# A change to a kernel

A Trainium2 kernel in Tile. Each change is traced through the code before it is run; then its result is given, and at the end why.

## The inputs

From the reference program:

~~~python
D_MODEL = 2048
BATCH = 1
SEQ = 256
DEPTH = 1
DEC_BATCH = 8
DEC_SEQ = 4
PAST_LEN = 2048
PAGE_SIZE = 128
D_MIX = D_MODEL
D_CONV = D_MIX // 2
N_CONV_HEADS = 4
D_POOL = D_MIX - D_CONV
N_POOL_GROUPS = 4
POOL_GROUP_W = D_POOL // N_POOL_GROUPS
POOL_WINDOWS = (2, 4, 8, 16)
POOL_MAX = 16
CONV_W = 31
D_FF = 4 * D_MODEL
D_IN = 2 * D_CONV + D_POOL
EPS = 1e-6
kernel_name = "hymba_style_conformer_conv_multiscale_pool_decoder_step"
_drawn_inputs = setup_inputs
def setup_inputs(seed: int = 0) -> dict:
    key = jax.random.key(seed)
    ks = jax.random.split(key, 20)
    n = jax.random.normal
    f32 = jnp.float32
    return {
        "x_prompt": n(ks[0], (BATCH, SEQ, D_MODEL), f32),
        "x_sample": n(ks[1], (DEC_BATCH, DEC_SEQ, D_MODEL), f32),
        "state_conv": 0.5 * n(ks[2], (DEPTH, DEC_BATCH, CONV_W - 1, D_CONV), f32),
        "state_pool": n(ks[3], (DEPTH, DEC_BATCH, POOL_MAX - 1, D_POOL), f32),
        "norm1_g": 1.0 + 0.02 * n(ks[4], (DEPTH, D_MODEL), f32),
        "w_in": n(ks[5], (DEPTH, D_MODEL, D_IN), f32) * D_MODEL ** -0.5,
        "b_in": 0.02 * n(ks[6], (DEPTH, D_IN), f32),
        "conv_w": n(ks[7], (DEPTH, CONV_W, D_CONV), f32) * CONV_W ** -0.5,
        "conv_b": 0.02 * n(ks[8], (DEPTH, D_CONV), f32),
        "ln_g": 1.0 + 0.02 * n(ks[9], (DEPTH, D_CONV), f32),
        "ln_b": 0.02 * n(ks[10], (DEPTH, D_CONV), f32),
        "pool_w": n(ks[11], (DEPTH, N_POOL_GROUPS, POOL_GROUP_W, POOL_GROUP_W), f32) * POOL_GROUP_W ** -0.5,
        "pool_scale": 1.0 + 0.1 * n(ks[12], (DEPTH, D_POOL), f32),
        "w_out": n(ks[13], (DEPTH, D_MIX, D_MODEL), f32) * D_MIX ** -0.5,
        "norm2_g": 1.0 + 0.02 * n(ks[14], (DEPTH, D_MODEL), f32),
        "w_ff1": n(ks[15], (DEPTH, D_MODEL, D_FF), f32) * D_MODEL ** -0.5,
        "w_ff2": n(ks[16], (DEPTH, D_FF, D_MODEL), f32) * D_FF ** -0.5,
        "norm_f": 1.0 + 0.02 * n(ks[17], (D_MODEL,), f32),
    }
def setup_inputs(seed=0):
    import zlib
    import numpy as np
    out = dict(_drawn_inputs(seed))
    spreads = {}
    factors = {'conv_b': 3.792, 'ln_g': 6.448, 'ln_b': 7.948, 'norm2_g': 3.435, 'norm_f': 2.812}
    for name, (base, spread) in spreads.items():
        noise = np.random.default_rng([zlib.crc32(name.encode()), seed]).standard_normal(out[name].shape)
        drawn = base * np.exp(spread * noise) if base else spread * noise
        out[name] = __import__('jax').numpy.asarray(drawn.astype(out[name].dtype))
    for name, factor in factors.items():
        out[name] = (out[name] * factor).astype(out[name].dtype)
    return out
~~~

## The kernel

This version passes the check below.

~~~python
import itertools
from contextlib import ExitStack, contextmanager, nullcontext
import concourse.bass as bass
import concourse.tile as tile
from concourse import mybir
from concourse._compat import with_exitstack
from concourse.masks import make_identity
F32 = mybir.dt.float32
F32R = mybir.dt.float32r
AF = mybir.ActivationFunctionType
ALU = mybir.AluOpType
AX = mybir.AxisListType
PSUM = bass.MemoryType.PSUM
P = 128
D = 2048
SEQ = 256
NB, NS = 8, 4
T = SEQ + NB * NS
TB = T // 3
DC = DP = 1024
DFF = 8192
CW = 31
CH = CW - 1
PH = 15
POOL_MAX = 16
EPS = 1e-6
KT = D // P
N8 = DC // P
WINDOWS = (2, 4, 8, 16)
FCH = 2048
US = CH + NS
UO = CH + SEQ
UL = UO + NB * US
ZS = PH + NS
ZO = PH + SEQ
ZL = ZO + NB * ZS
LATER = 1000000
GROUPS = (3, 2, 1, 0)
SEQUENCE = [(_s[0], int(_s[1])) for _s in "c0 c1 c2 c3 c4 p3 c5 p2 P3 c6 p1 P2 p0 P1 c7 P0".split()]
def weight_blocks():
    yield "pool_w", 0, (0, P)
    for kind, i in SEQUENCE:
        if kind != "P":
            cols = (i * P, DC + i * P) if kind == "c" else (2 * DC + 2 * i * P, 2 * DC + (2 * i + 1) * P)
            for r in range(0, D, 1024):
                yield "w_in", r, cols
    for r in (DC, 0):
        for c in range(0, D, 256):
            yield "w_out", r, (c, c + P)
    for ch in range(0, DFF, FCH):
        for c in range(ch, ch + FCH, 256):
            for r in range(0, D, 1024):
                yield "w_ff1", r, (c, c + P)
        for c in range(0, D, 256):
            for r in range(ch, ch + FCH, 1024):
                yield "w_ff2", r, (c, c + P)
TURN = "110100" * 4 + "01" * 6 + "1100" * 3
WAYS = {"c2": "GVGV", "c3": "GDGG", "c4": "GDGD", "p3": "GDDG", "c5": "GDGD", "c": "GGGV", "p": "GVVG", "w0": "VV", "w": "GG", "ff": "VV"}
VEC = (("norm1_g", 16), ("b_in", 24), ("conv_b", 8), ("ln_g", 8), ("ln_b", 8), ("pool_scale", 8), ("norm2_g", 16), ("norm_f", 16))
OFF, NV = {}, 0
for _k, _n in VEC:
    OFF[_k] = NV
    NV += _n
NG = VEC[0][1]
CWO = NV
NV += N8 * CW
@with_exitstack
def trunk_kernel(ctx: ExitStack, tc: tile.TileContext, io):
    nc = tc.nc
    const = ctx.enter_context(tc.tile_pool(name="const", bufs=1))
    rowp = ctx.enter_context(tc.tile_pool(name="rowp", bufs=2))
    wraw = ctx.enter_context(tc.tile_pool(name="wraw", bufs=6))
    wspl = ctx.enter_context(tc.tile_pool(name="wspl", bufs=5))
    actp = ctx.enter_context(tc.tile_pool(name="actp", bufs=8))
    tmpp = ctx.enter_context(tc.tile_pool(name="tmpp", bufs=8))
    prdp = ctx.enter_context(tc.tile_pool(name="prdp", bufs=2))
    acc = ctx.enter_context(tc.tile_pool(name="acc", bufs=2, space=PSUM))
    cvp = ctx.enter_context(tc.tile_pool(name="cvp", bufs=2, space=PSUM))
    msp = ctx.enter_context(tc.tile_pool(name="msp", bufs=1, space=PSUM))
    seen = {}
    def nm(s):
        seen[s] = seen.get(s, 0) + 1
        return f"{s}{seen[s]}"
    @contextmanager
    def later(by=LATER):
        tc.cur_priority += by
        yield
        tc.cur_priority -= by
    def row(name):
        return rowp.tile([P, T], F32, name=nm(name), tag="row")
    def rows(t):
        return t[:, 1:3, :], t[:, 0:4:3, :]
    def act2(name, **kw):
        return rows(actp.tile([P, 4, T], F32R, name=nm(name), **(kw or {"tag": "act"})))
    def tmp(name, n=T, tag="tmp", bufs=2):
        return tmpp.tile([P, n], F32, name=nm(name), tag=tag, bufs=bufs)
    def ms(name):
        return msp.tile([P, 2, 512], F32, name=nm(name), tag="ms")
    def f32(t):
        return t.bitcast(F32)
    def both(r):
        return r[:, None, :T].to_broadcast([P, 2, T])
    def windows(ap, n):
        (step, parts), (far, groups), (near, size) = ap.ap
        return bass.AP(ap.tensor, ap.offset, [[step, parts], [far, groups], [near, size - n + 1], [near, n]])
    def samples(ap, n):
        return ap.rearrange("p (b t) -> p b t", t=n)
    vec = const.tile([P, NV], F32, name="vec")
    xT = const.tile([P, KT, T], F32, name="xT")
    u_all = const.tile([P, N8, UL], F32, name="u_all")
    zp = ctx.enter_context(tc.tile_pool(name="zp", bufs=1))
    z_all = zp.tile([P, N8, ZL], F32, name="z_all", tag="z")
    def v(key, j):
        return vec[:, OFF[key] + j : OFF[key] + j + 1]
    def raw_tile():
        return wraw.tile([P, 4, 256], F32, name=nm("wr"), tag="wr")
    blocks = iter(range(5, io["w"].shape[0]))
    def load():
        src, raw = io["w"][next(blocks)], []
        for h in range(2):
            raw.append((raw_tile(), src[:, 4 * h : 4 * h + 4, :]))
            nc.sync.dma_start(*raw[-1])
        return raw
    def load_pool(g):
        raw, src = raw_tile(), io["w"][0]
        nc.sync.dma_start(raw[:, 0:2, :], src[:, 2 * g : 2 * g + 2, :])
        return raw
    raws = []
    def by_pair(t):
        return t[:].rearrange("p (i k) c -> p i k c", i=2)
    def first_weights(k, queue, blocks):
        src = io["w"][1 + k // 8 : 4 + k // 8 : 2].rearrange("b p k c -> p b k c")
        queue.dma_start(raws[k // 2][:, blocks], src[:, blocks, k % 8 : k % 8 + 2, :])
    def first_load(k):
        raws.append(by_pair(raw_tile()))
        nc.sync.dma_start(xT[:, k : k + 2, :], io["xT"][:, k : k + 2, :])
        if k:
            first_weights(k, nc.sync, slice(0, 2))
        else:
            first_weights(k, nc.scalar, slice(0, 1))
            first_weights(k, nc.sync, slice(1, 2))
    nc.sync.dma_start(vec[:, 0:NG], io["vec"][:, 0:NG])
    for k in range(0, 12, 2):
        first_load(k)
    ones = const.tile([P, P], F32, name="ones")
    nc.vector.memset(ones, 1.0 / DC)
    few = const.tile([P, 1], F32, name="few")
    def load_table(func, src):
        return nc.scalar.activation(few[: src.shape[0], :], src, func)
    load_table(AF.Sqrt, ones[:, 0:1])
    warm = ms("warm")
    for j in range(9):
        nc.tensor.matmul(warm[:, 0, 0:P], ones, ones, start=True, stop=True)
    ident = const.tile([TB, TB], F32, name="ident", padded_shape=[TB, TB + 40])
    make_identity(nc, ident)
    rcnt = const.tile([P, 2 * POOL_MAX - 3], F32, name="rcnt")
    for w in WINDOWS:
        for t in range(w - 1):
            nc.gpsimd.memset(rcnt[:, w - 2 + t : w - 1 + t], w / (t + 1))
    nc.gpsimd.memset(u_all[:, :, 0:CH], 0.0)
    means = const.tile([P, P], F32R, name="means")
    nc.vector.tensor_scalar(means, ones, DC / D, None, op0=ALU.mult)
    cst = const.tile([P, 32], F32, name="cst")
    eps, mean_d = cst[:, 0:1], cst[:, 1:2]
    nc.vector.memset(eps, EPS)
    nc.vector.memset(mean_d, 1.0 / D)
    def inverse_root(mean, root, y, out):
        nc.vector.reciprocal(y, root)
        nc.vector.scalar_tensor_tensor(out=root, in0=mean, scalar=EPS, in1=y, op0=ALU.add, op1=ALU.mult)
        nc.vector.scalar_tensor_tensor(out=root, in0=root, scalar=-0.5, in1=y, op0=ALU.mult, op1=ALU.mult)
        nc.vector.scalar_tensor_tensor(out=out, in0=root, scalar=1.5, in1=y, op0=ALU.add, op1=ALU.mult)
    def rsqrt_sums(parts, scale, after=None):
        pq = ms("pt")
        pt = pq[:, 0, :]
        for n, t in enumerate(parts):
            for j in range(3):
                last = mm(pt[:TB, j : j + 1], t[:, j * TB : (j + 1) * TB], ones[:, 0:1], start=n + j == 0, stop=n == len(parts) - 1 and j == 2)
        st = const.tile([TB, 12], F32, name=nm("st"))
        s = [st[:, 3 * j : 3 * j + 3] for j in range(4)]
        nc.vector.tensor_scalar(s[0], pt[:TB, 0:3], scale * DC, EPS, op0=ALU.mult, op1=ALU.add)
        nc.scalar.activation(s[1], s[0], AF.Sqrt)
        if after is not None:
            load_table(after, s[1][:, 0:1])
        nc.vector.reciprocal(s[2], s[1])
        nc.vector.tensor_tensor(s[3], s[2], s[2], op=ALU.mult)
        nc.vector.scalar_tensor_tensor(out=s[3], in0=s[3], scalar=-0.5, in1=s[0], op0=ALU.mult, op1=ALU.mult)
        nc.vector.scalar_tensor_tensor(out=s[2], in0=s[3], scalar=1.5, in1=s[2], op0=ALU.add, op1=ALU.mult)
        return s[2], pq[:, 1, :T], last
    def spread(sums):
        s, pr, _ = sums
        for j in range(3):
            last = mm(pr[:, j * TB : (j + 1) * TB], s[:, j : j + 1].to_broadcast([TB, P]), ident, start=j == 0, stop=j == 2)
        return pr, last
    turns = {}
    def split_part(raw, src, hi, lo, way):
        nc.scalar.copy(hi, raw)
        if way == "D":
            nc.scalar.activation(lo, f32(hi), AF.Copy, scale=-1.0)
            nc.gpsimd.dma_start(lo, src, accum_op=ALU.add)
        elif way == "V":
            nc.vector.tensor_tensor(lo, raw, f32(hi), op=ALU.subtract)
        else:
            for j in range(0, raw.shape[1], 2):
                nc.gpsimd.tensor_tensor(lo[:, j : j + 2, :], raw[:, j : j + 2, :], f32(hi[:, j : j + 2, :]), op=ALU.subtract)
    def spl():
        return [wspl.tile([P, 4, 256], F32R, name=nm("w" + part), tag="w" + part) for part in ("hi", "lo")]
    def columns(hi, lo, k, m):
        return hi[:, k, m * P : (m + 1) * P], lo[:, k, m * P : (m + 1) * P]
    def split(halves, stage="ff"):
        parts = []
        for raw, src in halves:
            turns[stage] = turns.get(stage, -1) + 1
            parts.append(spl())
            ways = WAYS.get(stage) or WAYS[stage[0]]
            split_part(raw, src, *parts[-1], ways[turns[stage] % len(ways)])
        return lambda k, m: columns(*parts[k // 4], k % 4, m)
    chain = []
    def mm(*args, **kw):
        with tc.issue_after(chain[-1]) if chain else nullcontext():
            last = nc.tensor.matmul(*args, **kw)
        if chain:
            chain[0] = last.ins
        return last
    def gemm(banks, rhs, m_outer=False, between={}, classes="", by_part=False):
        n = len(rhs)
        gets = ready.pop(0)
        todo, begins = [], {}
        if by_part:
            for k in range(0, n, 2):
                sets = [range(len(banks))] if k else [range(2), range(2, len(banks))]
                for last, ms_ in enumerate(sets, 1 - len(sets)):
                    for part, (w, x) in enumerate(((0, 0), (1, 0), (0, 1))):
                        if last == 0:
                            begins[len(todo)] = (k, None, k + 1)[part]
                        todo += [(k + (1 - d if x else d), m, w, x) for m in ms_ for d in range(2)]
        else:
            pairs = [(k, m) for k in range(0, n, 2) for m in range(len(banks))]
            if m_outer:
                pairs.sort(key=lambda km: km[1])
            for k, m in pairs:
                if m == 0:
                    begins[len(todo)] = k
                todo += [(k + d, m, w, x) for d, w, x in ((0, 0, 0), (1, 0, 0), (0, 1, 0), (1, 1, 0), (1, 0, 1), (0, 0, 1))]
        head = todo[: len(classes)]
        for j, c in enumerate(classes):
            todo[j] = next(p for p in head if (p[0] + p[3]) % 2 == int(c))
            head.remove(todo[j])
        ends = {m: [f(j for j, p in enumerate(todo) if p[1] == m) for f in (min, max)] for m in range(len(banks))}
        ahead = None
        for j, (k, m, w, x) in enumerate(todo):
            if begins.get(j) in between:
                ahead = between[begins[j]]()
            with tc.issue_after(ahead.ins) if ahead is not None and not chain else nullcontext():
                last = mm(banks[m][:, :T], gets[k // 8](k % 8, m)[w], rhs[k][x], start=j == ends[m][0], stop=j == ends[m][1])
        ready.extend(itertools.islice(weights, 1))
        return last.ins
    def bank2():
        return acc.tile([P, 2, 512], F32, name=nm("ac"), tag="ac")
    def each(bk):
        return [bk[:, m, :] for m in range(2)]
    def halves(x2):
        return [(x2[0][:, m, :], x2[1][:, m, :]) for m in range(2)]
    hx, firsts = [], []
    def first_split(k0):
        firsts.append([by_pair(t) for t in spl()])
        raw, hi, lo = raws[k0 // 2], *firsts[k0 // 2]
        blocks = [slice(i, i + 1) for i in range(2)] if k0 < 4 else [slice(0, 2)]
        hx.extend(halves(act2("hx")))
        nc.scalar.copy(hi[:, blocks[0]], raw[:, blocks[0]])
        for k in range(k0, k0 + 2):
            if k == 0:
                nc.vector.tensor_scalar(hx[k][0], xT[:, k, :], v("norm1_g", k), None, op0=ALU.mult)
            else:
                nc.scalar.activation(hx[k][0], xT[:, k, :], AF.Copy, scale=v("norm1_g", k))
        for b in blocks[1:]:
            nc.scalar.copy(hi[:, b], raw[:, b])
        for b in blocks:
            nc.vector.tensor_tensor(lo[:, b], raw[:, b], f32(hi[:, b]), op=ALU.subtract)
        for k in (k0 + 1, k0):
            hh, hl = hx[k]
            nc.vector.scalar_tensor_tensor(out=hl, in0=xT[:, k, :], scalar=v("norm1_g", k), in1=f32(hh), op0=ALU.mult, op1=ALU.subtract)
    for k in range(0, KT, 2):
        if k >= 12:
            first_load(k)
        first_split(k)
    nc.sync.dma_start(vec[:, NG:NV], io["vec"][:, NG:NV])
    korder = [2 * g + m for g in GROUPS for m in range(2)]
    def pool_weights(g):
        raw, (hi, lo) = load_pool(g), spl()
        split_part(raw[:, 0:2, :], None, hi[:, 0:2, :], lo[:, 0:2, :], "V")
        return lambda k, m: columns(hi, lo, k, m)
    def weight_groups():
        yield [lambda k, m, h=h: [t[:, m // 2, k % 2, m % 2 * P : (m % 2 + 1) * P] for t in firsts[4 * h + k // 2]] for h in range(2)]
        for kind, i in SEQUENCE[2:]:
            yield [pool_weights(i)] if kind == "P" else [split(load(), f"{kind}{i}") for _ in range(2)]
        for j in range(8):
            get = split(load(), f"w{j}")
            yield [lambda k, m, get=get: get(korder[k], m)]
        for _ in range(8):
            yield [split(load())]
        for _ in range(2 * DFF // 256):
            yield [split(load()) for _ in range(2)]
    weights = weight_groups()
    ready = [next(weights)]
    scratch = z_all[:].rearrange("p k t -> p (k t)")[:, 0 : 5 * 2 * T].rearrange("p (n k t) -> p n k t", n=5, t=T)
    tot = [scratch[:, 0], scratch[:, 1]]
    def squares():
        nc.scalar.copy(scratch[:, :, :, 0:1], f32(firsts[2][0])[:, 1, 1, 0:10].rearrange("p (n k t) -> p n k t", n=5, t=1))
        for q in range(8):
            xq = xT[:, 2 * q : 2 * q + 2, :]
            a = q // 4
            dst = scratch[:, 2 + q % 3] if q % 4 else tot[a]
            nc.scalar.activation(dst, xq, AF.Square)
            if q % 4:
                nc.vector.tensor_tensor(tot[a], tot[a], dst, op=ALU.add)
        nc.vector.tensor_tensor(tot[0], tot[0], tot[1], op=ALU.add)
        nc.vector.tensor_tensor(tot[0][:, 0, :], tot[0][:, 0, :], tot[0][:, 1, :], op=ALU.add)
        return [tot[0][:, 0, :]]
    rb = row("rb")
    cs, pcs = [], []
    sum_c = tmpp.tile([P, 2, T], F32, name="sum_c", tag="ag2", bufs=2)
    def history(i):
        nc.sync.dma_start(u_all[:, i, UO:UL], io["hist_c"][:, i, :])
    def conv_products(i, **kw):
        history(i)
        banks = each(bank2())
        gemm(banks, hx, **kw)
        return banks
    def conv_pair(i, banks):
        up = u_all[:, i, 0:UO]
        us = samples(u_all[:, i, UO:UL], US)
        ta, gate = [b[:, :T] for b in banks]
        for b in (gate, ta):
            nc.vector.tensor_tensor(b, b, rb, op=ALU.mult)
        tg = tmpp.tile([P, 2, T], F32, name=nm("tg"), tag="ag", bufs=2)[:, 0, :]
        nc.scalar.activation(tg, gate, AF.Sigmoid, bias=v("b_in", 8 + i))
        for out, a, b in ((up[:, CH:UO], ta[:, :SEQ], tg[:, :SEQ]), (us[:, :, CH:US], samples(ta[:, SEQ:T], NS), samples(tg[:, SEQ:T], NS))):
            nc.vector.scalar_tensor_tensor(out=out, in0=a, scalar=v("b_in", i), in1=b, op0=ALU.add, op1=ALU.mult)
        if i % 2 == 0:
            cs.append(actp.tile([P, 2, T], F32, name=nm("c"), tag="c", bufs=4))
        c = cs[i // 2][:, i % 2, :]
        with later():
            if i % 2 == 0:
                pcs.append(cvp.tile([P, 2, SEQ], F32, name=nm("pc"), tag="cv"))
            pc = pcs[i // 2][:, i % 2, :]
            cwv = vec[:, CWO + i * CW : CWO + (i + 1) * CW]
            nc.scalar.activation(pc, up[:, 0:SEQ], AF.Identity, bias=v("conv_b", i), scale=cwv[:, 0:1])
            for w in range(1, CW):
                dst = pc if w < CW - 1 else c[:, 0:SEQ]
                nc.vector.scalar_tensor_tensor(out=dst, in0=up[:, w : w + SEQ], scalar=cwv[:, w : w + 1], in1=pc, op0=ALU.mult, op1=ALU.add)
            prd = prdp.tile([P, NB, NS, CW + 1], F32, name=nm("prd"), tag="prd")
            nc.scalar.activation(prd[:, :, :, CW], ones[:, 0 : NB * NS].rearrange("p (b t) -> p b t", t=NS), AF.Identity, bias=v("conv_b", i), scale=0.0)
            nc.gpsimd.tensor_tensor(prd[:, :, :, 0:CW], windows(us, CW), cwv[:, None, None, :].to_broadcast([P, NB, NS, CW]), op=ALU.mult)
            cso = c[:, SEQ:T]
            nc.vector.tensor_reduce(samples(cso, NS), prd, axis=AX.X, op=ALU.add)
            if i % 2 and 1 < i < N8 - 1:
                for m in range(2):
                    nc.gpsimd.tensor_tensor(sum_c[:, m, :], (cs[0] if i == 3 else sum_c)[:, m, :], cs[i // 2][:, m, :], op=ALU.add)
            if i == N8 - 2:
                for part in (sum_c[:, 1, :], c):
                    nc.gpsimd.tensor_tensor(sum_c[:, 0, :], sum_c[:, 0, :], part, op=ALU.add)
    dd = {}
    def pool_group(g):
        nc.sync.dma_start(z_all[:, 2 * g : 2 * g + 2, ZO:ZL], io["hist_p"][:, 2 * g : 2 * g + 2, :])
        bk = bank2()
        gemm(each(bk), hx)
        z = z_all[:, 2 * g : 2 * g + 2, :]
        tz = tmpp.tile([P, 2, T], F32, name=nm("tz"), tag="ag", bufs=2)
        nc.vector.tensor_tensor(tz, bk[:, :, :T], both(rb), op=ALU.mult)
        for m in range(2):
            b_in = v("b_in", 16 + 2 * g + m)
            nc.scalar.activation(z[:, m, PH:ZO], tz[:, m, 0:SEQ], AF.Identity, bias=b_in)
            nc.scalar.activation(samples(z[:, m, ZO:ZL], ZS)[:, :, PH:ZS], samples(tz[:, m, SEQ:T], NS), AF.Identity, bias=b_in)
        s, w = z, 1
        while w < WINDOWS[g]:
            s2 = tmpp.tile([P, 2, ZL], F32, name=nm("s"), tag="s", bufs=2)
            for m in range(2):
                nc.gpsimd.tensor_tensor(s2[:, m, 2 * w - 1 :], s[:, m, 2 * w - 1 :], s[:, m, w - 1 : ZL - w], op=ALU.add)
            s, w = s2, 2 * w
        d = tmpp.tile([P, 2, T], F32, name=nm("d"), tag="ag2", bufs=2)
        first_sums = s[:, :, PH : PH + w - 1]
        nc.gpsimd.tensor_tensor(first_sums, first_sums, rcnt[:, None, w - 2 : 2 * w - 3].to_broadcast([P, 2, w - 1]), op=ALU.mult)
        nc.vector.scalar_tensor_tensor(out=d[:, :, 0:SEQ], in0=s[:, :, PH:ZO], scalar=1.0 / w, in1=z[:, :, PH:ZO], op0=ALU.mult, op1=ALU.subtract)
        news = [x[:, :, ZO:ZL].rearrange("p m (b t) -> p m b t", t=ZS)[:, :, :, PH:] for x in (s, z)]
        nc.gpsimd.tensor_scalar(news[0], news[0], 1.0 / w, None, op0=ALU.mult)
        nc.gpsimd.tensor_tensor(d[:, :, SEQ:T].rearrange("p m (b t) -> p m b t", t=NS), news[0], news[1], op=ALU.subtract)
        dh, dl = act2("dx", tag="p", bufs=4)
        nc.scalar.copy(dh, d)
        nc.vector.tensor_tensor(dl, d, f32(dh), op=ALU.subtract)
        dd[g] = dh, dl
    mixp = {}
    def pool_products(g):
        bk = ms("pp")
        gemm(each(bk), halves(dd[g]))
        for m, (mh, ml) in enumerate(halves(dd[g])):
            i = 2 * g + m
            nc.scalar.activation(mh, bk[:, m, :T], AF.Copy, scale=v("pool_scale", i))
            nc.vector.scalar_tensor_tensor(out=ml, in0=bk[:, m, :T], scalar=v("pool_scale", i), in1=f32(mh), op0=ALU.mult, op1=ALU.subtract)
            mixp[i] = (mh, ml)
    for i in range(2):
        history(i)
    diag = []
    pair0 = each(bank2())
    pair1 = [cvp.tile([P, 512], F32, name=nm("ac"), tag="cv") for m in range(2)]
    def first_sums():
        diag.append(rsqrt_sums(squares(), 1.0 / D, AF.Sigmoid))
        return diag[0][2]
    def first_rows():
        pr, last = spread(diag[0])
        nc.scalar.copy(rb, pr)
        return last
    chain.append(gemm(pair0 + pair1, hx, between={15: first_sums}, classes="01" * 18 + TURN, by_part=True))
    third = conv_products(2, between={2: first_rows}, classes="01" * 9 + TURN)
    nc.gpsimd.memset(z_all[:, :, 0:PH], 0.0)
    conv_pair(0, pair0)
    conv_pair(1, pair1)
    conv_pair(2, third)
    for kind, i in SEQUENCE[3:]:
        if (kind, i) == ("P", 1):
            chain.clear()
        if kind == "c":
            conv_pair(i, conv_products(i, classes=TURN if i == 5 else ""))
        elif kind == "p":
            pool_group(i)
        else:
            pool_products(i)
    load_table(AF.Sqrt, f32(mixp[1][0])[:, 0:1])
    with later(2 * LATER):
        nc.sync.dma_start(io["u_out"], u_all[:, :, UO - CH : UL])
        nc.sync.dma_start(io["z_out"], z_all[:, :, ZO - PH : ZL])
    norm = {}
    def ln_mean():
        norm["mean"] = ms("pmean")[:, 0, :T]
        mm(norm["mean"], ones, sum_c[:, 0, :], start=True, stop=False)
        return mm(norm["mean"], ones, cs[-1][:, 1, :], start=False, stop=True)
    def ln_sums():
        ssc = None
        for c in cs:
            nc.vector.tensor_tensor(c, c, norm["mean"][:, None, :].to_broadcast([P, 2, T]), op=ALU.subtract)
            q = tmpp.tile([P, 2, T], F32, name=nm("q2"), tag="ag" if ssc is None else "ag2", bufs=2)
            nc.scalar.activation(q, c, AF.Square)
            if ssc is None:
                ssc = q
            else:
                nc.vector.tensor_tensor(ssc, ssc, q, op=ALU.add)
        nc.vector.tensor_tensor(ssc[:, 0, :], ssc[:, 0, :], ssc[:, 1, :], op=ALU.add)
        norm["sums"] = rsqrt_sums([ssc[:, 0, :]], 1.0 / DC, AF.Silu)
        return norm["sums"][2]
    def ln_rows():
        norm["rows"], last = spread(norm["sums"])
        return last
    BETWEEN = {5: {4: ln_mean}, 6: {6: ln_sums}, 7: {2: ln_rows}}
    behind = nullcontext()
    for g in range(8):
        bk = bank2()
        with behind:
            last = gemm(each(bk), [mixp[k] for k in korder], between=BETWEEN.get(g, {}), classes=TURN if g == 2 else "")
        behind = tc.issue_after(last) if g > 3 else nullcontext()
        x2 = xT[:, 2 * g : 2 * g + 2, :]
        nc.vector.tensor_tensor(x2, x2, bk[:, :, :T], op=ALU.add)
    mixc = []
    for j, c in enumerate(cs):
        n = tmpp.tile([P, 2, T], F32, name=nm("n"), tag="ag", bufs=2)
        nc.vector.tensor_tensor(n, c, norm["rows"][:, None, :].to_broadcast([P, 2, T]), op=ALU.mult)
        for m in range(2):
            i = 2 * j + m
            nc.scalar.activation(n[:, m, :], n[:, m, :], AF.Silu, bias=v("ln_b", i), scale=v("ln_g", i))
        mh, ml = act2("mx")
        nc.scalar.copy(mh, n)
        nc.vector.tensor_tensor(ml, n, f32(mh), op=ALU.subtract)
        mixc += halves((mh, ml))
    x1 = []
    ss2 = row("ss2")
    last = None
    for g in range(8):
        bk = bank2()
        last = gemm(each(bk), mixc, classes=TURN if g == 2 else "")
        x2 = xT[:, 2 * g : 2 * g + 2, :]
        nc.vector.tensor_tensor(x2, x2, bk[:, :, :T], op=ALU.add)
        if g < 4:
            a2 = halves(act2("ax", tag="p", bufs=4))
        elif g < 6:
            if g == 4:
                ax45 = zp.tile([P, N8 * ZL], F32R, name="ax45", tag="z")
                ax45 = ax45[:, 32 : 32 + 8 * T].rearrange("p (g r t) -> p g r t", g=2, r=4)
            a2 = halves(rows(ax45[:, g - 4]))
        else:
            a2 = []
            for m in range(2):
                t2 = actp.tile([P, 2, T], F32R, name=nm("ax"), tag="c", bufs=4)
                a2.append((t2[:, 1 - m, :], t2[:, m, :]))
        for m, (ah, al) in enumerate(a2):
            k = 2 * g + m
            xk = xT[:, k, :]
            nc.scalar.activation(ah, xk, AF.Copy, scale=v("norm2_g", k))
            nc.vector.scalar_tensor_tensor(out=al, in0=xk, scalar=v("norm2_g", k), in1=f32(ah), op0=ALU.mult, op1=ALU.subtract)
            x1.append((ah, al))
            if k == 0:
                nc.scalar.activation(ss2, xk, AF.Square)
            else:
                q2 = tmp("q")
                nc.scalar.activation(q2, xk, AF.Square)
                nc.gpsimd.tensor_tensor(ss2, ss2, q2, op=ALU.add)
    rows2 = []
    def second_rows():
        hl = actp.tile([P, 4, T], F32R, name="hl", tag="act")
        hi, lo = hl[:, 1, :], hl[:, 0, :]
        nc.scalar.copy(hi, ss2)
        nc.vector.tensor_tensor(lo, ss2, f32(hi), op=ALU.subtract)
        bk, r2 = ms("mean2"), row("r2")
        mean, root = bk[:, 0, :T], bk[:, 1, :T]
        mm(mean, means, hi, start=True, stop=False)
        last = mm(mean, means, lo, start=False, stop=True)
        nc.scalar.activation(root, mean, AF.Sqrt, bias=eps)
        inverse_root(mean, root, r2, r2)
        rows2.append(r2)
        return last
    for ch in range(DFF // FCH):
        fx, done = [], []
        for g in range(FCH // 256):
            bk = bank2()
            gemm(each(bk), x1, between={2: second_rows} if ch == 0 and g == 1 else {}, classes="01" * 6 + TURN if ch == 0 and g == 1 else "")
            if ch == 0 and g == 2:
                chain.clear()
            done.append(bk)
            if ch or g:
                for bk in done:
                    t = tmpp.tile([P, 2, T], F32, name=nm("t"), tag="ag", bufs=2)
                    nc.vector.scalar_tensor_tensor(out=t, in0=bk[:, :, :T], scalar=0.0, in1=both(rows2[0]), op0=ALU.max, op1=ALU.mult)
                    f = tmpp.tile([P, 2, T], F32, name=nm("f"), tag="ag2", bufs=2)
                    nc.scalar.activation(f, t, AF.Square)
                    fh, fl = act2("fx")
                    nc.scalar.copy(fh, f)
                    nc.vector.tensor_tensor(fl, f, f32(fh), op=ALU.subtract)
                    fx += halves((fh, fl))
                done = []
        last = ch == DFF // FCH - 1
        for g in range(8):
            bk = bank2()
            banks = each(bk)
            if last and g == 7:
                banks[1] = bank2()[:, 1, :]
            gemm(banks, fx, m_outer=last and g == 7)
            for m in range(2):
                k = 2 * g + m
                xk = xT[:, k, :]
                if last:
                    nc.vector.tensor_tensor(xk, xk, banks[m][:, :T], op=ALU.add)
                    if k == 0:
                        ssf = row("ssf")
                        nc.scalar.activation(ssf, xk, AF.Square)
                    else:
                        qf = tmp("q")
                        nc.scalar.activation(qf, xk, AF.Square)
                        if k < KT - 1:
                            nc.vector.tensor_tensor(ssf, ssf, qf, op=ALU.add)
                    nc.scalar.activation(xk, xk, AF.Copy, scale=v("norm_f", k))
                elif m:
                    x2 = xT[:, 2 * g : 2 * g + 2, :]
                    nc.vector.tensor_tensor(x2, x2, bk[:, :, :T], op=ALU.add)
    ends, again = ms("ends"), cvp.tile([P, 512], F32, name="again", tag="cv")[:, :T]
    sums_f, rows_f = ends[:TB, 0, 0:3], ends[:, 1, :T]
    idle = cvp.tile([P, 512], F32, name="idle", tag="cv")
    for n, (part, busy) in enumerate(((ssf, 3), (qf, 4))):
        for j in range(3):
            last = nc.tensor.matmul(sums_f[:, j : j + 1], part[:, j * TB : (j + 1) * TB], mean_d[:, 0:1], start=n + j == 0, stop=n == 1 and j == 2)
        with tc.issue_after(last.ins):
            for j in range(busy):
                nc.tensor.matmul(idle[:, 0:P], ones, ones, start=True, stop=True)
    root, first, s_f = [cst[:TB, 2 + 3 * j : 5 + 3 * j] for j in range(3)]
    nc.scalar.activation(root, sums_f, AF.Sqrt, bias=eps[:TB, :])
    inverse_root(sums_f, root, first, s_f)
    for spread_f in (rows_f, again):
        for j in range(3):
            nc.tensor.matmul(spread_f[:, j * TB : (j + 1) * TB], s_f[:, j : j + 1].to_broadcast([TB, P]), ident, start=j == 0, stop=j == 2)
    rf = row("rf")
    queues = (nc.sync, nc.scalar)
    def finish(eng, r, pieces):
        for j, (k0, n) in enumerate(pieces):
            xk = xT[:, k0 : k0 + n, :]
            eng.tensor_tensor(xk, xk, r[:, None, :].to_broadcast([P, n, T]), op=ALU.mult)
            queues[j % 2].dma_start(io["yT"][:, k0 : k0 + n, :], xk)
    finish(nc.vector, rows_f, ((0, 1), (1, 1), (2, 2), (4, 2), (6, 3), (9, 3)))
    nc.scalar.copy(rf, again)
    finish(nc.gpsimd, rf, [(k, 1) for k in range(12, KT)])
def kernel(**inputs):
    import numpy as np
    import concourse.bacc as _bacc
    import concourse.tile as _tile
    from concourse import mybir as _mybir
    from concourse.bass_utils import run_bass_kernel_spmd as _run
    a = {k: np.asarray(x) for k, x in inputs.items()}
    def cols(x):
        return x.reshape(-1, P).T
    def history(x, room):
        h = x.shape[1]
        x = np.pad(x, ((0, 0), (0, NS), (0, 0))).reshape(NB, room, N8, P)
        return x.transpose(3, 2, 0, 1).reshape(P, N8, NB * room)
    def block(name, row, cols):
        w = a[name].reshape(-1, a[name].shape[-1])[row : row + 1024]
        w = np.concatenate([w[:, c : c + P] for c in cols], axis=1)
        return w.reshape(8, P, 256).transpose(1, 0, 2)
    conv_w = a["conv_w"][0].reshape(CW, N8, P).transpose(2, 1, 0).reshape(P, N8 * CW)
    x = np.concatenate([a["x_prompt"].reshape(SEQ, D), a["x_sample"].reshape(NB * NS, D)])
    arrays = {
        "vec": np.concatenate([cols(a[k].reshape(-1)) for k, _ in VEC] + [conv_w], axis=1),
        "xT": x.T.reshape(KT, P, T).transpose(1, 0, 2),
        "hist_c": history(a["state_conv"][0], US),
        "hist_p": history(a["state_pool"][0], ZS),
        "w": np.stack([block(*b) for b in weight_blocks()]),
    }
    arrays = {f"in_{k}": np.ascontiguousarray(x) for k, x in arrays.items()}
    outs = {"yT": (P, KT, T), "u_out": (P, N8, UL - UO + CH), "z_out": (P, N8, ZL - ZO + PH)}
    nc = _bacc.Bacc("TRN2", target_bir_lowering=False, num_devices=1)
    io = {k[3:]: nc.dram_tensor(k, x.shape, _mybir.dt.from_np(x.dtype), kind="ExternalInput").ap() for k, x in arrays.items()}
    for k, shape in outs.items():
        io[k] = nc.dram_tensor(f"out_{k}", shape, F32, kind="ExternalOutput").ap()
    with _tile.TileContext(nc, schedule_with_timeline_sim=True) as tc:
        trunk_kernel(tc, io)
    r = _run(nc, [arrays], core_ids=[0]).results[0]
    y = r["out_yT"].transpose(1, 0, 2).reshape(D, T).T
    def state(x, h):
        x = x.transpose(2, 1, 0).reshape(-1, N8 * P)
        return x[None, None, :h], x[h:].reshape(1, NB, h + NS, N8 * P)[:, :, NS:]
    cp, cs = state(r["out_u_out"], CH)
    pp, ps = state(r["out_z_out"], PH)
    return tuple(np.ascontiguousarray(o) for o in (y[:SEQ].reshape(1, SEQ, D), y[SEQ:].reshape(NB, NS, D), cp, pp, cs, ps))
~~~

## The check

Each version is built for the chip and then run in the instruction-level simulator with its race detector on. The run must end, and the outputs must be finite and agree with the reference within bounds. A version can fail by a data race, a semaphore race, a deadlock, NaN or inf, wrong values, a read of memory that it has not written, or a refusal by the build. The simulator fills memory that was never written with NaN and refuses most reads of bytes that still belong to an earlier tile. Tile gives a tile its slot at its first write; tiles of one tag take their slots in the order in which the code first writes them, while other ready work may be reordered; a deadlock over slots is found when the kernel is built. The race detector takes semaphore waits and drains, with what follows from them, as order. Queue order serves between TensorE's matmuls and transposes, except in the row-tile case below; on another engine it does not order a compute instruction's write after an earlier compute instruction's read, whatever the distance. It also counts as data races, when nothing orders them, two engines on one PSUM bank and 32-partition quadrant, reads included; two matmuls from different row tiles of one tiling mode into one bank and quadrant; and two Pool instructions in which different Q7 cores both read or both write the same 16 partitions, the cores being counted from each operand's start partition. A wait on an engine's compute instruction covers its earlier compute instructions. Most reads of SBUF or PSUM bytes last written under another tensor's name are refused, padding included.

## Change 1, to the kernel above

~~~diff
--- before.py
+++ after.py
@@ -161,14 +161,15 @@
     means = const.tile([P, P], F32R, name="means")
     nc.vector.tensor_scalar(means, ones, DC / D, None, op0=ALU.mult)
     cst = const.tile([P, 32], F32, name="cst")
+    unit = const.tile([P, P], F32R, name="unit")
     eps, mean_d = cst[:, 0:1], cst[:, 1:2]
     nc.vector.memset(eps, EPS)
     nc.vector.memset(mean_d, 1.0 / D)
-    def inverse_root(mean, root, y, out):
-        nc.vector.reciprocal(y, root)
-        nc.vector.scalar_tensor_tensor(out=root, in0=mean, scalar=EPS, in1=y, op0=ALU.add, op1=ALU.mult)
-        nc.vector.scalar_tensor_tensor(out=root, in0=root, scalar=-0.5, in1=y, op0=ALU.mult, op1=ALU.mult)
-        nc.vector.scalar_tensor_tensor(out=out, in0=root, scalar=1.5, in1=y, op0=ALU.add, op1=ALU.mult)
+    def inverse_root(mean, half, y):
+        nc.scalar.activation(y, mean, AF.Abs_reciprocal_sqrt, bias=eps[: y.shape[0], :])
+        nc.vector.scalar_tensor_tensor(out=half, in0=y, scalar=-0.5, in1=y, op0=ALU.mult, op1=ALU.mult)
+        nc.vector.scalar_tensor_tensor(out=half, in0=mean, scalar=EPS, in1=half, op0=ALU.add, op1=ALU.mult)
+        nc.vector.scalar_tensor_tensor(out=y, in0=half, scalar=1.5, in1=y, op0=ALU.add, op1=ALU.mult)
     def rsqrt_sums(parts, scale, after=None):
         pq = ms("pt")
         pt = pq[:, 0, :]
@@ -221,7 +222,7 @@
         if chain:
             chain[0] = last.ins
         return last
-    def gemm(banks, rhs, m_outer=False, between={}, classes="", by_part=False):
+    def gemm(banks, rhs, added=None, m_outer=False, between={}, classes="", by_part=False):
         n = len(rhs)
         gets = ready.pop(0)
         todo, begins = [], {}
@@ -245,13 +246,16 @@
         for j, c in enumerate(classes):
             todo[j] = next(p for p in head if (p[0] + p[3]) % 2 == int(c))
             head.remove(todo[j])
+        if added:
+            at = next(j for j, p in enumerate(todo) if p[1] == 1)
+            todo[at:at] = [(n, 1, None, x) for x in range(2)]
         ends = {m: [f(j for j, p in enumerate(todo) if p[1] == m) for f in (min, max)] for m in range(len(banks))}
         ahead = None
         for j, (k, m, w, x) in enumerate(todo):
             if begins.get(j) in between:
                 ahead = between[begins[j]]()
             with tc.issue_after(ahead.ins) if ahead is not None and not chain else nullcontext():
-                last = mm(banks[m][:, :T], gets[k // 8](k % 8, m)[w], rhs[k][x], start=j == ends[m][0], stop=j == ends[m][1])
+                last = mm(banks[m][:, :T], unit if w is None else gets[k // 8](k % 8, m)[w], added[x] if w is None else rhs[k][x], start=j == ends[m][0], stop=j == ends[m][1])
         ready.extend(itertools.islice(weights, 1))
         return last.ins
     def bank2():
@@ -508,15 +512,18 @@
         nc.scalar.copy(hi, ss2)
         nc.vector.tensor_tensor(lo, ss2, f32(hi), op=ALU.subtract)
         bk, r2 = ms("mean2"), row("r2")
-        mean, root = bk[:, 0, :T], bk[:, 1, :T]
+        mean = bk[:, 0, :T]
         mm(mean, means, hi, start=True, stop=False)
         last = mm(mean, means, lo, start=False, stop=True)
-        nc.scalar.activation(root, mean, AF.Sqrt, bias=eps)
-        inverse_root(mean, root, r2, r2)
+        inverse_root(mean, tmp("q"), r2)
         rows2.append(r2)
         return last
     for ch in range(DFF // FCH):
         fx, done = [], []
+        if ch == 1:
+            whole = tmp("q")[:, 0:P]
+            make_identity(nc, whole)
+            nc.scalar.copy(unit, whole)
         for g in range(FCH // 256):
             bk = bank2()
             gemm(each(bk), x1, between={2: second_rows} if ch == 0 and g == 1 else {}, classes="01" * 6 + TURN if ch == 0 and g == 1 else "")
@@ -540,11 +547,18 @@
             banks = each(bk)
             if last and g == 7:
                 banks[1] = bank2()[:, 1, :]
-            gemm(banks, fx, m_outer=last and g == 7)
+                xh, xl = (t[:, 0, :] for t in act2("xx"))
+                nc.scalar.copy(xh, xT[:, KT - 1, :])
+                nc.vector.tensor_tensor(xl, xT[:, KT - 1, :], f32(xh), op=ALU.subtract)
+            gemm(banks, fx, added=(xh, xl) if last and g == 7 else None, m_outer=last and g == 7)
             for m in range(2):
                 k = 2 * g + m
                 xk = xT[:, k, :]
-                if last:
+                if last and k == KT - 1:
+                    qf = tmp("q")
+                    nc.scalar.activation(qf, banks[m][:, :T], AF.Square)
+                    nc.vector.tensor_scalar(xk, banks[m][:, :T], v("norm_f", k), None, op0=ALU.mult)
+                elif last:
                     nc.vector.tensor_tensor(xk, xk, banks[m][:, :T], op=ALU.add)
                     if k == 0:
                         ssf = row("ssf")
@@ -552,8 +566,7 @@
                     else:
                         qf = tmp("q")
                         nc.scalar.activation(qf, xk, AF.Square)
-                        if k < KT - 1:
-                            nc.vector.tensor_tensor(ssf, ssf, qf, op=ALU.add)
+                        nc.vector.tensor_tensor(ssf, ssf, qf, op=ALU.add)
                     nc.scalar.activation(xk, xk, AF.Copy, scale=v("norm_f", k))
                 elif m:
                     x2 = xT[:, 2 * g : 2 * g + 2, :]
@@ -567,9 +580,8 @@
         with tc.issue_after(last.ins):
             for j in range(busy):
                 nc.tensor.matmul(idle[:, 0:P], ones, ones, start=True, stop=True)
-    root, first, s_f = [cst[:TB, 2 + 3 * j : 5 + 3 * j] for j in range(3)]
-    nc.scalar.activation(root, sums_f, AF.Sqrt, bias=eps[:TB, :])
-    inverse_root(sums_f, root, first, s_f)
+    half, s_f = [cst[:TB, 2 + 3 * j : 5 + 3 * j] for j in range(2)]
+    inverse_root(sums_f, half, s_f)
     for spread_f in (rows_f, again):
         for j in range(3):
             nc.tensor.matmul(spread_f[:, j * TB : (j + 1) * TB], s_f[:, j : j + 1].to_broadcast([TB, P]), ident, start=j == 0, stop=j == 2)
~~~

### Trace

1. The diff, hunk by hunk.
   - A const tile `unit`, [128,128] F32R, is added. `inverse_root` now takes `(mean, half, y)` and uses `Abs_reciprocal_sqrt` plus three VectorE steps.
   - `gemm` gains `added`, which inserts two entries `(n, 1, None, x)` ahead of the first m = 1 entry. The matmul call picks `unit` and `added[x]` where `w is None`.
   - `second_rows` drops `root` in bank 1 of "mean2" and takes `tmp("q")` as `half`.
   - At `ch == 1`, `whole = tmp("q")[:, 0:P]` becomes an identity and is copied to `unit`.
   - In the last chunk at g = 7, `act2("xx")` (pool `actp`, tag "act") receives the hi/lo split of `xT[:, 15, :]`, and goes to `gemm` as `added`.
   - For k = 15, the square and the `norm_f` scaling read PSUM `banks[1]` directly. The `k < KT - 1` guard goes.
   - The tail uses `half` = cst 2:5 and `s_f` = cst 5:8.

2. `inverse_root` arithmetic. With a = mean + EPS and y ≈ a^-1/2: half = -0.5·y·y, then half = (mean + EPS)·half = -0.5·a·y², then y = (half + 1.5)·y. That is one Newton step. Each VectorE instruction has at most one PSUM input (`mean`), which the Trainium skill's PSUM page requires. `y` is written by the activation before it is read, and `half` is written whole before its first read. `bias=eps[: y.shape[0], :]` gives 128 rows in `second_rows` and TB = 96 in the tail, matching the outputs. The skill warns about `Rsqrt` and `Reciprocal` accuracy; it does not speak of this function by name. The Newton step reduces a table error in any case.

3. `unit`: who writes it before it is read? `make_identity(nc, whole)` fills the 128 columns of a "tmp" tile, and `nc.scalar.copy(unit, whole)` writes all of `unit` at ch = 1. Its only readers are in the gemm at ch = 3, g = 7. The write precedes the read in code, so Tile adds the dependency. Columns 128 to 287 of the temporary are never read. This closes.

4. The todo list at ch = 3, g = 7. `fx` holds 8 groups × 2 = 16 entries, so n = 16. `m_outer=True` sorts the pairs so that the 8 pairs of m = 0 come first: 8 × 6 = 48 entries, j = 0 to 47. `at` = 48. The two added entries take j = 48 and 49, and the 48 fx entries of m = 1 take j = 50 to 97. `ends` is computed after the insertion, so ends[1] = [48, 97]: start falls on the added hi product and stop on the last fx product. The shifted `begins` does no harm, since `between` is `{}` there. The conditional expressions skip `gets[2]` and `rhs[16]`, so no index leaves its list. The sum in `banks[1]` is xT[15] plus the product. The arithmetic closes.

5. Where does "xx" live? `act2("xx")` has no kw, so `{"tag": "act"}` applies, and `actp` has `bufs=8`. Which tiles hold the 8 slots at that point? In ch = 3 each of g = 0 to 7 runs `for bk in done` once, as `if ch or g` is true for ch = 3, and each trip calls `act2("fx")`: 8 tiles, tag "act". The axs use "p", "z" and "c"; mx and hl are long released. So all 8 slots are held by the 8 fx tiles of this chunk once they have been written, and "xx" is the ninth tile of the tag.

6. Can one of the 8 fx slots come free before `nc.scalar.copy(xh, ...)`? A fx tile is released after all of its accessors. Tile pair g supplies fx entries 2g and 2g+1, both of which are read in every gemm of the second loop, g = 0 to 7. In the g = 7 gemm each is read at m = 0 (j in 0 to 47) and again at m = 1 (j in 50 to 97). For the first tile, entries k = 0 and 1, the last reads are j = 50 to 55. So the earliest release of any fx tile lies after j = 55.

7. Can j = 50 to 55 run without "xx"? They write `banks[1][:, :T]`, the same PSUM region that j = 48 and 49 write, and j = 48 carries start. They are therefore ordered after 48 and 49 as writes of the same bytes. j = 48 reads `added[0]` = xh, which is written by the copy that needs the slot. The chain is: the copy to xh waits for a slot; the slot waits for the release of a fx tile; the release waits for j ≥ 50; j ≥ 50 waits for j = 48; j = 48 waits for the copy. It is a cycle.

8. Does any escape exist? Could "xx" get its slot ahead of a fx tile by priority? Tiles of a tag are first written in code order, and the xx copy stands after all 8 fx writes. Its data makes that impossible to advance as well as pointless: a fx tile pushed back would be the ninth, while g = 0's gemm needs all of them. Could an older slot serve? The slots before held the ch = 2 fx tiles, and the 8 fx tiles of ch = 3 reuse every one of them. A second bank for m = 1 (`bank2()[:, 1, :]`) separates PSUM but not the SBUF slots. The passing kernel needs exactly 8 "act" tiles here, so it fits. With the ninth, the count is 9 against 8 and no release comes in time.

9. The remaining places. For k = 15, m = 1, ScalarE `Square` and VectorE `tensor_scalar` read the same bank; Tile serializes two engines on one bank. `tensor_scalar` writes `xT[:, 15, :]` after the xh and xl reads, which Tile tracks. `ssf` now sums k = 0 to 14 without the guard, and since the k = 15 branch is separate, `qf` in the tail is the k = 15 square; the final two-part sum is right. `tmp("q")` tiles in tag "tmp" are short-lived, with two slots. `half` and `s_f` do not overlap in `cst`. `xh` and `xl` are rows 1 and 0 of the tile, fully written.

10. Weighing. The arithmetic, the operands and the identity all hold. The slot cycle of steps 5 to 7 does not depend on a schedule: nine tiles of a tag with eight slots are live together, with the ninth needed before any of the eight can be released. Deadlocks over slots are found when the kernel is built, so the forecast is that the build stops on a deadlock before any value is computed.

Verdict before the run: it deadlocks (chance of passing: 4 in 100).

### Result

The version deadlocked.

~~~text
DeadlockException: Deadlock detected!
Tile xx1_11394 (needed by I-11395, InstTensorCopy from kernel.py::551) is waiting for a slot of tag 'act' of pool 'actp' (bufs=8); all of that tag's slots are held by fx25_9577, fx26_9705, fx27_9833, fx28_9961, fx29_10089, fx30_10217, fx31_10345, fx32_10473.
If the tiles on a line above must be live at the same time, raise bufs= for their tag or give some of them another tag.
  line 630, in kernel: with _tile.TileContext(nc, schedule_with_timeline_sim=True) as tc:
~~~

## Trying a fix

Step 7 found this cycle: `xx1_11394` is the ninth tile of tag 'act' with `bufs=8`, and I-11395, the copy to `xh`, waits on `fx25_9577` to `fx32_10473`. The tile needs a tag whose slots are free by then; "p", of equal shape, is idle once `x1` has been read.

~~~diff
--- before.py
+++ after.py
@@ -548,5 +548,5 @@
             if last and g == 7:
                 banks[1] = bank2()[:, 1, :]
-                xh, xl = (t[:, 0, :] for t in act2("xx"))
+                xh, xl = (t[:, 0, :] for t in act2("xx", tag="p", bufs=4))
                 nc.scalar.copy(xh, xT[:, KT - 1, :])
                 nc.vector.tensor_tensor(xl, xT[:, KT - 1, :], f32(xh), op=ALU.subtract)
~~~

The four "p" slots hold the `ax` tiles of g = 0 to 3, whose last readers are the first-loop products of ch = 3. Those need nothing from "xx", so a slot comes free before the last gemm and the cycle is gone. Shape and `bufs` match, so no space is added. The remaining risk is what the deadlock hid: the simulator's handling of `Abs_reciprocal_sqrt`, and the k = 15 reads of PSUM by two engines, which Tile orders. A pass is likely. Chance of passing: 85 in 100.

The patched version passed the check.

The run confirms that moving the `xx` tile to tag "p" removes the wait, and that the values stay within bounds, `Abs_reciprocal_sqrt` included; the patched version was not run on a chip. It cures the fault and keeps the whole change. The copy to `xh` now follows the last reads of the ax tile whose slot it takes, all in the first loop. No other printed place needs mending.

## Why change 1 failed

The rule, which the message's own advice bears out, is that tiles live together need as many slots as there are of them. A slot that only a later reader can free does not count for a tile needed before that reader. Before the change, no ninth 'act' tile was needed while the last chunk's eight fx tiles were held.

On a chip. The build stops while the instructions are being ordered, so no program exists and nothing reaches a chip.

The trace in hindsight. The forecast was right. Steps 5 to 7 decided it: nine tiles on eight slots, and the first release no earlier than after j = 55.

Step 8 is false in one place: "Its data makes that impossible to advance". Before the copy, `xT[:, KT - 1, :]` is last changed by the addition of the third chunk at g = 7, so its data is ready before the last chunk's fx tiles are finished. What holds the copy back is the order of first writes within the tag. Step 4 speaks of "The shifted `begins`", but nothing is shifted: with `m_outer=True` every key of `begins` lies between 0 and 42, ahead of the insertion at 48. Its conclusion that no harm is done stands.

The patched version passed, which bears out, within the check, the trace's judgement that `unit`, the inserted products and the k = 15 branch hold.

To carry over. When a change adds a tile to a shared tag, count the tiles live at its first write against `bufs`, and check whether any release comes before the first use that needs the new tile.
